# A change to a kernel

A Trainium2 kernel in Tile. Each change is traced through the code before it is run; then its result is given, and at the end why.

## The inputs

From the reference program:

~~~python
D_MODEL = 2048
BATCH = 1
SEQ = 256
DEPTH = 1
MEM_LEN = 256
CHUNK = 64
RET_HEADS = 4
RET_DK = 256
RET_DV = 256
GLA_HEADS = 4
GLA_DK = 128
GLA_DV = 256
GLA_LOWRANK = 16
GLA_TAU = 16.0
MIX_WIDTH = RET_HEADS * RET_DV + GLA_HEADS * GLA_DV
ROPE_BASE = 10000.0
MEM_HEADS = 4
MEM_HEAD_DIM = D_MODEL // MEM_HEADS
N_GROUPS = 4
EXPERTS_PER_GROUP = 8
N_EXPERTS = N_GROUPS * EXPERTS_PER_GROUP
EXPERT_FF = 512
FINE_TOP_K = 2
MOE_BLOCK = 128
LN_EPS = 1e-5
DEEPNORM_ALPHA = (2 * DEPTH) ** 0.25
DEEPNORM_BETA = (8 * DEPTH) ** -0.25
IN_SIZES = (RET_HEADS * RET_DK, RET_HEADS * RET_DK, RET_HEADS * RET_DV, RET_HEADS * RET_DV,
            GLA_HEADS * GLA_DK, GLA_HEADS * GLA_DK, GLA_HEADS * GLA_DV, GLA_HEADS * GLA_DV,
            GLA_LOWRANK)
IN_WIDTH = sum(IN_SIZES)
kernel_name = "hymba_retnet_gla_hmoe_deepnorm"
_drawn_inputs = setup_inputs
def setup_inputs(seed: int = 0) -> dict:
    key = jax.random.key(seed)
    ks = jax.random.split(key, 26)
    nrm = jax.random.normal
    L, D = DEPTH, D_MODEL
    offset = jax.random.randint(ks[2], (BATCH, 1), 0, 1024, dtype=jnp.int32)
    positions = offset + jnp.arange(SEQ, dtype=jnp.int32)[None, :]
    return {
        "x": nrm(ks[0], (BATCH, SEQ, D), jnp.float32),
        "mem": nrm(ks[1], (BATCH, MEM_LEN, D), jnp.float32),
        "positions": positions,
        "w_in": nrm(ks[3], (L, D, IN_WIDTH)) * D ** -0.5,
        "w_gla_a2": nrm(ks[4], (L, GLA_LOWRANK, GLA_HEADS * GLA_DK)) * GLA_LOWRANK ** -0.5,
        "b_gla_a": 0.1 * nrm(ks[5], (L, GLA_HEADS * GLA_DK)),
        "g_gla_norm": 1.0 + 0.02 * nrm(ks[6], (L, GLA_DV)),
        "w_mix_out": nrm(ks[7], (L, MIX_WIDTH, D)) * MIX_WIDTH ** -0.5 * DEEPNORM_BETA,
        "ln1_g": 1.0 + 0.02 * nrm(ks[8], (L, D)),
        "ln1_b": 0.02 * nrm(ks[9], (L, D)),
        "w_mq": nrm(ks[10], (L, D, D)) * D ** -0.5,
        "w_mk": nrm(ks[11], (L, D, D)) * D ** -0.5,
        "w_mv": nrm(ks[12], (L, D, D)) * D ** -0.5,
        "w_mo": nrm(ks[13], (L, D, D)) * D ** -0.5 * DEEPNORM_BETA,
        "ln2_g": 1.0 + 0.02 * nrm(ks[14], (L, D)),
        "ln2_b": 0.02 * nrm(ks[15], (L, D)),
        "w_route_group": nrm(ks[16], (L, D, N_GROUPS)) * D ** -0.5,
        "b_route_group": 0.01 * nrm(ks[17], (L, N_GROUPS)),
        "w_route_expert": nrm(ks[18], (L, D, N_EXPERTS)) * D ** -0.5,
        "b_route_expert": 0.01 * nrm(ks[19], (L, N_GROUPS, EXPERTS_PER_GROUP)),
        "w_exp_gate": nrm(ks[20], (L, N_EXPERTS, D, EXPERT_FF)) * D ** -0.5,
        "w_exp_up": nrm(ks[21], (L, N_EXPERTS, D, EXPERT_FF)) * D ** -0.5,
        "w_exp_down": nrm(ks[22], (L, N_EXPERTS, EXPERT_FF, D)) * EXPERT_FF ** -0.5 * DEEPNORM_BETA,
        "ln3_g": 1.0 + 0.02 * nrm(ks[23], (L, D)),
        "ln3_b": 0.02 * nrm(ks[24], (L, D)),
    }
def setup_inputs(seed=0):
    import zlib
    import numpy as np
    out = dict(_drawn_inputs(seed))
    spreads = {}
    factors = {'b_gla_a': 4.42,
     'g_gla_norm': 8.0,
     'b_route_group': 26.7,
     'b_route_expert': 13.577,
     'ln3_g': 8.314,
     'ln3_b': 8.186}
    for name, (base, spread) in spreads.items():
        noise = np.random.default_rng([zlib.crc32(name.encode()), seed]).standard_normal(out[name].shape)
        drawn = base * np.exp(spread * noise) if base else spread * noise
        out[name] = __import__('jax').numpy.asarray(drawn.astype(out[name].dtype))
    for name, factor in factors.items():
        out[name] = (out[name] * factor).astype(out[name].dtype)
    return out
~~~

## The kernel

This version passes the check below. Parts that the changes do not touch are left out, as marked.

~~~python
import math
from contextlib import ExitStack
import numpy as np
import concourse.bass as bass
import concourse.tile as tile
from concourse import mybir
from concourse.bass import ds
from concourse._compat import with_exitstack
F32 = mybir.dt.float32
F32R = mybir.dt.float32r
I32 = mybir.dt.int32
AF = mybir.ActivationFunctionType
OP = mybir.AluOpType
AX = mybir.AxisListType
PSUM = bass.MemoryType.PSUM
D = 2048
T = 256
EPS = 1e-5
ALPHA = 2.0 ** 0.25
NE = 32
FF = 512
CAP = 32
FIRST = 32
NU = 15
NH = 11
U0 = 11
U1 = 5
OVERFLOW = False
def bcast_rows(ap1d, n, off=0, parts=128):
    return bass.AP(tensor=ap1d.tensor, offset=ap1d.offset + off, ap=[[0, parts], [1, n]])
@with_exitstack
def layer(ctx: ExitStack, tc: tile.TileContext, a, out, dbg=None):
    nc = tc.nc
    pe, act, dve, pool, sp = nc.tensor, nc.scalar, nc.vector, nc.gpsimd, nc.sync
    cp = ctx.enter_context(tc.tile_pool(name="cp", bufs=1))
    up = ctx.enter_context(tc.tile_pool(name="up", bufs=NU))
    hp_ = ctx.enter_context(tc.tile_pool(name="hp", bufs=NH))
    sm = ctx.enter_context(tc.tile_pool(name="sm", bufs=2))
    ps = ctx.enter_context(tc.tile_pool(name="ps", bufs=4, space=PSUM))
    ctx.enter_context(tc.manual_schedule())
    if dbg is None:
        dbg = lambda *_: None
    def unit(shape, dt=F32, name="u"):
        return up.tile(shape, dt, name=name, tag="u")
    def half(shape, dt=F32, name="h"):
        return hp_.tile(shape, dt, name=name, tag="h")
    def s1(name, shape=(128, T), dt=F32):
        return sm.tile(list(shape), dt, name=name, tag="s1", bufs=6)
    def s2(name, shape=(128, 2, T), dt=F32):
        return sm.tile(list(shape), dt, name=name, tag="s2", bufs=9)
    def acc_ps(shape=(128, 512)):
        return ps.tile(list(shape), F32, name="acc", tag="acc")
    def aux_ps(shape):
        return ps.tile(list(shape), F32, name="aux", tag="aux")
    mm = pe.matmul
    x2 = a["x"][0]
    mem2 = a["mem"][0]
    w_in = a["w_in"][0]
    w_mix, w_mq, w_mk, w_mv, w_mo = (a[n][0] for n in ("w_mix_out", "w_mq", "w_mk", "w_mv", "w_mo"))
    pieces, raws, splits = [], {}, {}
    st_ = dict(loaded=0, split=0, taken=0)
    lim = dict(raw=2, u=0, h=0)
    SA = 2
    def dense_piece(w, c0, nk, ncol, k0):
        ap = w.rearrange("(k p) f -> p k f", p=128)[:, k0:k0 + nk, c0:c0 + ncol]
        def load():
            t = half([128, nk, ncol], name="wr")
            sp.dma_start(out=t, in_=ap)
            return t
        pieces.append((load, "raw", nk, ncol))
        return len(pieces) - 1
    out_ = dict(raw=0, u=0, h=0)
    def load_one():
        i = st_["loaded"]
        raws[i] = pieces[i][0]()
        out_[pieces[i][1]] += 1
        st_["loaded"] += 1
    def pump():
        while st_["loaded"] < len(pieces) and out_[pieces[st_["loaded"]][1]] < lim[pieces[st_["loaded"]][1]]:
            load_one()
    def take(i):
        while st_["loaded"] <= i:
            load_one()
        out_[pieces[i][1]] -= 1
        return raws.pop(i)
    def ensure_split(n):
        while st_["split"] < min(n, st_["ndense"]):
            i = st_["split"]
            _, _, nk, ncol = pieces[i]
            raw = take(i)
            hi = half([128, nk, ncol], F32R, name="wh")
            lo = half([128, nk, ncol], F32R, name="wl")
            act.activation(hi, raw, AF.Copy)
            dve.tensor_tensor(lo, raw, hi.bitcast(F32), op=OP.subtract)
            splits[i] = (hi, lo)
            st_["split"] += 1
            pump()
    def get_split(i):
        ensure_split(i + 1 + SA)
        pump()
        return splits.pop(i)
    bgq = []
    flags = set()
    def need(f):
        while f not in flags:
            yield False
    bgq2 = []
    def step1(queue):
        for g in list(queue):
            try:
                if next(g) is not False:
                    return True
            except StopIteration:
                queue.remove(g)
                return True
        return False
    def step():
        a = step1(bgq)
        return step1(bgq2) or a
    def drain(gens=None):
        if gens is None:
            while bgq or bgq2:
                assert step(), "background stuck"
        else:
            for g in gens:
                for r in g:
                    assert r is not False
    def l1_block(ids, xT, evac, nbg=1):
        accs = [acc_ps() for _ in range(2)]
        for q, i in enumerate(ids):
            hi, lo = get_split(i)
            for kc in range(2):
                K = 2 * q + kc
                xt = xT[K // 4][:, K % 4]
                for t in range(2):
                    xh, xl = xt[:, 0, t * 128:(t + 1) * 128], xt[:, 1, t * 128:(t + 1) * 128]
                    mm(accs[t], xh, hi[:, kc], start=(K == 0), stop=False)
                    mm(accs[t], xh, lo[:, kc], start=False, stop=False)
                    mm(accs[t], xl, hi[:, kc], start=False, stop=(K == 15))
            for _ in range(nbg):
                step()
        evac(accs)
    def l2_block(ids, xT, evac, nbg=1):
        accs = [acc_ps() for _ in range(2)]
        for q, i in enumerate(ids):
            hi, lo = get_split(i)
            for kc in range(4):
                K = q * 4 + kc
                xt = xT[K // 4][:, K % 4]
                for f in range(2):
                    wh, wl = hi[:, kc, f * 128:(f + 1) * 128], lo[:, kc, f * 128:(f + 1) * 128]
                    full = accs[f].rearrange("p (a b) -> p a b", a=2)
                    if K < 15:
                        mm(full, wh, xt, start=(K == 0), stop=False)
                        mm(accs[f][:, :T], wl, xt[:, 0], start=False, stop=False)
                    else:
                        mm(accs[f][:, :T], wl, xt[:, 0], start=False, stop=False)
                        mm(full, wh, xt, start=False, stop=True)
            for _ in range(nbg):
                step()
        evac(accs)
    def l2_sum(dst, acc, scale=None):
        t = s1("l2t")
        if scale is None:
            act.activation(t, acc[:, T:], AF.Copy)
            dve.tensor_tensor(dst, acc[:, :T], t, op=OP.add)
        else:
            act.activation(t, acc[:, T:], AF.Copy, scale=scale)
            dve.scalar_tensor_tensor(dst, acc[:, :T], scale, t, op0=OP.mult, op1=OP.add)
    def l1_ids(w, c0):
        return [dense_piece(w, c0, 2, 512, 2 * q) for q in range(8)]
    def l2_ids(w, c0):
        return [dense_piece(w, c0, 4, 256, 4 * q) for q in range(4)]
    ident = cp.tile([128, 128], F32, name="ident")
    ij = cp.tile([128, T], F32, name="ij")
    pool.iota(ij, pattern=[[1, T]], base=0, channel_multiplier=-1, allow_small_or_imprecise_dtypes=True)
    dve.tensor_scalar(ident, ij[:, :128], 0.0, None, op0=OP.is_equal)
    xtok = [unit([128, D], name=f"xtok{t}") for t in range(2)]
    for t in range(2):
        for c in range(2):
            sp.dma_start(out=xtok[t][:, c * 1024:(c + 1) * 1024],
                         in_=x2[t * 128:(t + 1) * 128, c * 1024:(c + 1) * 1024])
    eps_t = cp.tile([128, 1], F32, name="eps_t")
    pool.memset(eps_t, EPS)
    ones = cp.tile([128, 128], F32, name="ones")
    pool.memset(ones, 1.0)
    RQ, RK, RV, RG, GQ, GK, GV, GG, GL = 0, 1024, 2048, 3072, 4096, 4608, 5120, 6144, 7168
    ids = {}
    for h in range(2):
        ids["gq", h] = l2_ids(w_in, GQ + 256 * h)
        ids["gk", h] = l2_ids(w_in, GK + 256 * h)
    for b in range(2):
        ids["gv", b] = l1_ids(w_in, GV + 512 * b)
    for b in range(2):
        ids["rv", b] = l1_ids(w_in, RV + 512 * b)
    for h in range(4):
        ids["rk", h] = l2_ids(w_in, RK + 256 * h)
        ids["rq", h] = l2_ids(w_in, RQ + 256 * h)
    for b in range(2):
        ids["rg", b] = l1_ids(w_in, RG + 512 * b)
    for b in range(2):
        ids["gg", b] = l1_ids(w_in, GG + 512 * b)
    for b in range(8):
        ids["mk", b] = l2_ids(w_mk, 256 * b)
    for b in range(3):
        ids["mv", b] = l1_ids(w_mv, 512 * b)
    for b in range(4):
        ids["mix", b] = l1_ids(w_mix, 512 * b)
    ids["mv", 3] = l1_ids(w_mv, 512 * 3)
    for b in range(8):
        ids["mq", b] = l2_ids(w_mq, 256 * b)
    for b in range(4):
        ids["mo", b] = l1_ids(w_mo, 512 * b)
    st_["ndense"] = len(pieces)
    def make_T(src, dst, affine=None, eng_alt=False):
        for q in range(8):
            p = aux_ps([128, 2, T])
            for k in range(2):
                kc = 2 * q + k
                for t in range(2):
                    pe.transpose(p[:, k, t * 128:(t + 1) * 128], src[t][:, kc * 128:(kc + 1) * 128], ident)
            d = dst[q // 2][:, (q % 2) * 2:(q % 2) * 2 + 2]
            if affine is None:
                act.activation(d[:, :, 0], p, AF.Copy)
                dve.tensor_tensor(d[:, :, 1], p, d[:, :, 0].bitcast(F32), op=OP.subtract)
            else:
                g, b = affine
                f = s2("fT")
# ... lines 229 to 234 left out
    def split_T(name):
        return [unit([128, 4, 2, T], F32R, name=f"{name}{i}") for i in range(4)]
    xT = split_T("xT")
    gen = make_T(xtok, xT)
# ... lines 239 to 241 left out
    for _ in gen:
        pass
    cA = unit([128, D], name="cA")
    pos_i = cA[:, 0:T].bitcast(I32)
    pool.dma_start(pos_i, bcast_rows(a["positions"][0], T))
# ... lines 247 to 256 left out
    invf = cp.tile([128, 1], F32, name="invf")
    pool.dma_start(invf, a["inv_freq"])
    lnr = cp.tile([64, 128], F32, name="lnr")
    for i, n in enumerate(("ln1_g", "ln1_b", "ln2_g", "ln2_b")):
        pool.dma_start(lnr[16 * i:16 * i + 16], a[n].rearrange("l (k p) -> (l k) p", p=128))
    ln2g = cp.tile([128, 16], F32, name="ln2g")
    pool.dma_start(ln2g, a["ln2_g"].rearrange("l (p k) -> (l p) k", k=16))
    ln2b = cp.tile([128, 16], F32, name="ln2b")
    pool.dma_start(ln2b, a["ln2_b"].rearrange("l (p k) -> (l p) k", k=16))
    wr = cp.tile([128, 16, 36], F32, name="wr")
    pool.dma_start(wr[:, :, 0:4], a["w_route_group"][0].rearrange("(k p) f -> p k f", p=128))
    pool.dma_start(wr[:, :, 4:36], a["w_route_expert"][0].rearrange("(k p) f -> p k f", p=128))
    br = cp.tile([128, 36], F32, name="br")
    pool.dma_start(br[:, 0:4], bcast_rows(a["b_route_group"][0], 4))
    pool.dma_start(br[:, 4:36], bcast_rows(a["b_route_expert"][0].rearrange("g e -> (g e)"), 32))
    lnT = cp.tile([128, 64], F32, name="lnT")
    causal = cp.tile([128, T], F32, name="causal")
    ymask = cp.tile([128, 8, 128], mybir.dt.uint8, name="ymask")
    cB = unit([128, D], name="cB")
    sincos = cB[:, 0:512].rearrange("p (a b) -> p a b", a=2)
    Dm = cB[:, 512:2048].rearrange("p (h n) -> p h n", h=4)
    def bg_consts():
# ... lines 279 to 295 left out
        MAGIC = 12582912.0
# ... lines 297 to 305 left out
        PI = 3.1415925
# ... lines 307 to 326 left out
        yield True
    gqk = unit([128, 2, 4, T], name="gqk")
    vt, mixed = [], []
    rstat = cp.tile([128, 2, 4, 2], F32, name="rstat")
    gss = cp.tile([128, 2, 4], F32, name="gss")
    rrs = cp.tile([128, 2, 8], F32, name="rrs")
    def bg_gla():
        yield from need("consts")
        pg = aux_ps([128, 512])
        for k in range(4):
            for j in range(4):
                K = 4 * j + k
# ... lines 339 to 343 left out
        yield True
        lx = unit([128, 2, 2, 512], name="lx")
        la, ex = lx[:, 0], lx[:, 1]
        for t in range(2):
# ... lines 348 to 357 left out
        yield True
        gbE = unit([128, 2, 4, T], name="gbE")
        gb, E = gbE[:, 0], gbE[:, 1]
        for hp in range(2):
            pb = aux_ps([128, 2, T])
            for k in range(2):
                h = 2 * hp + k
                mm(pb[:, k], la[:, 0, h * 128:(h + 1) * 128], causal, start=True, stop=False)
                mm(pb[:, k, 128:], la[:, 1, h * 128:(h + 1) * 128], causal[:, :128], start=False, stop=True)
            act.activation(gb[:, 2 * hp:2 * hp + 2], pb, AF.Copy)
        yield True
        yield from need("gqk")
        dbg("gb", gb)
        gq, gk = gqk[:, 0], gqk[:, 1]
        Sa = unit([128, 3, 4, 128], name="Sa")
        S = [Sa[:, c] for c in range(3)]
        QK = [unit([128, 2, 4, T], name=f"QK{i}") for i in range(2)]
        QL = [t[:, 0] for t in QK]
        KL = [t[:, 1] for t in QK]
        levels = [1, 2, 4, 8, 16, 32, 64]
        def scores(qs, ks, mi):
            for c in range(2):
                p = aux_ps([128, 4, 128])
                for h in range(4):
                    mm(p[:, h], ks[:, h, c * 128:(c + 1) * 128], qs[:, h, c * 128:(c + 1) * 128],
                       start=True, stop=True)
                dve.copy_predicated(S[c], ymask[:, mi][:, None, :].to_broadcast([128, 4, 128]), p)
# ... lines 385 to 426 left out
        if not mixed:
            mixed.extend(unit([128, D], name=f"mixed{t}") for t in range(2))
        for hp in range(2):
            for t in range(2):
                po = aux_ps([128, 2, 256])
                for k in range(2):
# ... lines 433 to 436 left out
                    else:
                        mm(po[:, k], S[2][:, h], vt[0][:, vs], start=True, stop=False)
                        mm(po[:, k], S[1][:, h], vt[1][:, vs], start=False, stop=True)
                for k in range(2):
                    h = 2 * hp + k
# ... lines 442 to 446 left out
        g2 = sm.tile([128, 2, 4], F32, name="g2", bufs=1)
# ... lines 448 to 467 left out
    def bg_ret(h):
# ... lines 469 to 482 left out
        mm(po[:, 0], s[:, :128], vt[0][:, vs], start=True, stop=True)
        mm(po[:, 1], s[:, 128:256], vt[0][:, vs], start=True, stop=False)
        mm(po[:, 1], s[:, 256:], vt[1][:, vs], start=False, stop=True)
        for t in range(2):
            st = sm.tile([128, 6], F32, name="st", bufs=2)
# ... lines 488 to 491 left out
        if h == 3:
            r2 = sm.tile([128, 2, 4], F32, name="r2", bufs=1)
# ... lines 494 to 502 left out
    def ev_gqk(which, hp):
        def evac(accs):
            for f in range(2):
                h = 2 * hp + f
                l2_sum(gqk[:, which, h], accs[f], scale=128.0 ** -0.5 if which == 0 else None)
        return evac
    def ev_v(c0):
        def evac(accs):
            for t in range(2):
                act.activation(vt[t][:, c0:c0 + 512], accs[t], AF.Copy)
        return evac
# ... lines 514 to 536 left out
    flags.add("gqk")
    vt.extend(unit([128, D], name=f"vt{t}") for t in range(2))
    for b in range(2):
        l1_block(ids["gv", b], xT, ev_v(1024 + 512 * b))
# ... lines 541 to 547 left out
    for b in range(2):
        l1_block(ids["rg", b], xT, ev_gate(512 * b, False))
    mtok = [unit([128, D], name=f"mtok{t}") for t in range(2)]
    for t in range(2):
        sp.dma_start(out=mtok[t], in_=mem2[t * 128:(t + 1) * 128])
# ... lines 553 to 558 left out
    dbg("mixed1", mixed[1])
    kT = [unit([128, 8, T], name=f"kT{i}") for i in range(2)]
    mT = split_T("mT")
    def bg_mT():
        yield True
        yield from make_T(mixed, mT)
        pl = aux_ps([128, 64])
        pe.transpose(pl, lnr, ident[:64, :64])
        act.activation(lnT, pl, AF.Copy)
        yield True
    bgq.append(bg_mT())
    def ev_k(b):
        def evac(accs):
            for f in range(2):
                i = 2 * b + f
                l2_sum(kT[i // 8][:, i % 8], accs[f])
        return evac
    for b in range(8):
        l2_block(ids["mk", b], memT, ev_k(b))
    drain()
    vm = [unit([128, D], name=f"vm{t}") for t in range(2)]
    def ev_vm(b):
        def evac(accs):
            for t in range(2):
                act.activation(vm[t][:, 512 * b:512 * b + 512], accs[t], AF.Copy)
        return evac
    for b in range(3):
        l1_block(ids["mv", b], memT, ev_vm(b))
    h1 = [unit([128, D], name=f"h1_{t}") for t in range(2)]
    lnst = cp.tile([128, 2, 4, 6], F32, name="lnst")
    lnmv = cp.tile([128, 2, 2], F32, name="lnmv")
    lnrs = cp.tile([128, 2, 2], F32, name="lnrs")
    def load_res(b):
        xr = unit([128, 2, 1024], name="xr")
        sp.dma_start(out=xr, in_=x2.rearrange("(t p) d -> p t d", p=128)[:, :, 1024 * b:1024 * b + 1024])
        return xr
    def ev_mix(b, xr):
        def evac(accs):
            for t in range(2):
                d = h1[t][:, 512 * b:512 * b + 512]
                dve.scalar_tensor_tensor(d, xr[:, t, (b % 2) * 512:(b % 2) * 512 + 512], ALPHA, accs[t],
                                         op0=OP.mult, op1=OP.add)
                dve.bn_stats(lnst[:, t, b], d)
        return evac
    def ln_rstd():
        for t in range(2):
            dve.bn_aggr(lnmv[:, t], lnst[:, t].rearrange("p a b -> p (a b)"))
        act.activation(lnrs[:, :, 0], lnmv[:, :, 1], AF.Sqrt, bias=eps_t)
        dve.reciprocal(lnrs[:, :, 1], lnrs[:, :, 0])
    def normalize(h, on_act):
        for t in range(2):
            if t in on_act:
                nb = sm.tile([128, 1], F32, name="nb", bufs=2)
                dve.scalar_tensor_tensor(nb, lnmv[:, t, 0:1], -1.0, lnrs[:, t, 1:2], op0=OP.mult, op1=OP.mult)
                act.activation(h[t], h[t], AF.Identity, scale=lnrs[:, t, 1:2], bias=nb)
            else:
                dve.tensor_scalar(h[t], h[t], lnmv[:, t, 0:1], lnrs[:, t, 1:2], op0=OP.subtract, op1=OP.mult)
# ... lines 616 to 622 left out
    def bg_h1T():
        yield True
        yield from make_T(h1, h1T, affine=(lnT[:, 0:16], lnT[:, 16:32]))
# ... lines 626 to 628 left out
    def bg_affine(h, g1, b1):
        gt = unit([128, D], name="lng")
        bt = unit([128, D], name="lnb")
        sp.dma_start(out=gt, in_=bcast_rows(g1, D))
        sp.dma_start(out=bt, in_=bcast_rows(b1, D))
# ... lines 634 to 642 left out
    ISC = 512.0 ** -0.5
    qTs = {}
    def ev_q(b):
        h, hf = divmod(b, 2)
        def evac(accs):
            if hf == 0:
                qTs[h] = half([128, 4, T], name="qT")
            for f in range(2):
                l2_sum(qTs[h][:, 2 * hf + f], accs[f])
        return evac
    def bg_att(h):
# ... lines 654 to 660 left out
        mx = sm.tile([128, 4, 2], F32, name="mx", bufs=2)
# ... lines 662 to 695 left out
    wrg = cp.tile([128, 16, 36], F32, name="wrg")
    gsum = cp.tile([128, 2, 36], F32, name="gsum")
    def bg_router_consts():
        dve.tensor_tensor(wrg, wr, lnT[:, 32:48, None].to_broadcast([128, 16, 36]), op=OP.mult)
        dve.tensor_tensor(wr, wr, lnT[:, 48:64, None].to_broadcast([128, 16, 36]), op=OP.mult)
        yield True
        p = aux_ps([128, 2, 36])
        for s, w in ((0, wrg), (1, wr)):
            for kc in range(16):
                mm(p[:, s], ones, w[:, kc], start=(kc == 0), stop=(kc == 15))
        act.activation(gsum[:, 0], p[:, 0], AF.Copy)
        dve.tensor_tensor(gsum[:, 1], p[:, 1], br, op=OP.add)
        yield True
# ... lines 709 to 730 left out
                   start=(kc == 0), stop=(kc == 15))
        yield True
    def ev_mo(b):
        def evac(accs):
            assert "affine" in flags
            for t in range(2):
                d = h1[t][:, 512 * b:512 * b + 512]
                dve.scalar_tensor_tensor(d, d, ALPHA, accs[t], op0=OP.mult, op1=OP.add)
                dve.bn_stats(lnst[:, t, b], d)
        return evac
    wg, wu, wd = a["w_exp_gate"][0], a["w_exp_up"][0], a["w_exp_down"][0]
    eids = {}
    def gu_piece(e, q):
        def load():
            t = unit([128, 2, 2, FF], name="gu")
            for s, w in ((0, wg), (1, wu)):
                sp.dma_start(out=t[:, :, s], in_=w[e].rearrange("(p k) f -> p k f", k=16)[:, 2 * q:2 * q + 2])
            return t
        pieces.append((load, "u", 0, 0))
        return len(pieces) - 1
    def dn_piece(e, k, c):
        def load():
            t = half([128, 1024], name="dn")
            sp.dma_start(out=t, in_=wd[e][k * 128:(k + 1) * 128, c * 1024:(c + 1) * 1024])
            return t
        pieces.append((load, "h", 0, 0))
        return len(pieces) - 1
    for e in range(NE):
        eids[e] = [gu_piece(e, q) for q in range(8)], [dn_piece(e, k, c) for k in range(4) for c in range(2)]
    bgq2.append(bg_affine(h1, a["ln1_g"][0], a["ln1_b"][0]))
    bgq2.append(bg_router_consts())
    for b in range(4):
        if b == 2:
            lim["u"] = 7
        l1_block(ids["mo", b], oT, ev_mo(b))
        if b < 3:
            bgq.append(bg_router(b))
    drain()
    lim["u"], lim["h"] = U0, NH
    pump()
    h2 = h1
    for _ in bg_router(3):
        pass
    ln_rstd()
    normalize(h2, (0, 1))
    dbg("n2", h2[0])
    rt = ctx.enter_context(tc.tile_pool(name="rt", bufs=1))
    def r(shape, name):
        return rt.tile([128] + shape, F32, name=name)
    desc = r([8], "desc")
    pool.iota(desc, pattern=[[-1, 8]], base=8, channel_multiplier=0, allow_small_or_imprecise_dtypes=True)
    io1 = r([CAP], "io1")
    pool.iota(io1, pattern=[[1, CAP]], base=1, channel_multiplier=0, allow_small_or_imprecise_dtypes=True)
    ustr = r([128], "ustr")
    dve.tensor_scalar(ustr, ij[:, :128], 0.0, None, op0=OP.is_gt)
    lg = r([2, 36], "lg")
    for t in range(2):
        nm = r([1], f"nm{t}")
        dve.tensor_scalar(nm, lnmv[:, t, 0:1], -1.0, None, op0=OP.mult)
        dve.scalar_tensor_tensor(lg[:, t], gsum[:, 0], nm, pr_[t], op0=OP.mult, op1=OP.add)
        dve.scalar_tensor_tensor(lg[:, t], lg[:, t], lnrs[:, t, 1:2], gsum[:, 1], op0=OP.mult, op1=OP.add)
    dbg("lg", lg)
    def bc(ap, shape):
        return ap.to_broadcast([128] + shape)
    def softmax(dst, src, n, nm):
        m, s = r([2, 1], nm + "m"), r([2, 1], nm + "s")
        dve.tensor_reduce(m, src, axis=AX.X, op=OP.max)
        dve.tensor_tensor(dst, src, bc(m, [2, n]), op=OP.subtract)
        act.activation(dst, dst, AF.Exp)
        dve.tensor_reduce(s, dst, axis=AX.X, op=OP.add)
        dve.reciprocal(s, s)
        dve.tensor_tensor(dst, dst, bc(s, [2, n]), op=OP.mult)
    def first_max(oh, p, n, nm):
        m, k = r([2, 1], nm + "x"), r([2, 1], nm + "k")
        dve.tensor_reduce(m, p, axis=AX.X, op=OP.max)
        dve.tensor_tensor(oh, p, bc(m, [2, n]), op=OP.is_equal)
        dve.tensor_tensor(oh, oh, bc(desc[:, None, :n], [2, n]), op=OP.mult)
        dve.tensor_reduce(k, oh, axis=AX.X, op=OP.max)
        dve.tensor_tensor(oh, oh, bc(k, [2, n]), op=OP.is_equal)
        return m
    pgr, oh4 = r([2, 4], "pgr"), r([2, 4], "oh4")
    softmax(pgr, lg[:, :, 0:4], 4, "g")
    psel = first_max(oh4, pgr, 4, "g")
    fsel4, fsel = r([2, 8, 4], "fsel4"), r([2, 8], "fsel")
    dve.tensor_tensor(fsel4, lg[:, :, 4:36].rearrange("p t (g e) -> p t e g", g=4),
                      bc(oh4[:, :, None, :], [2, 8, 4]), op=OP.mult)
    dve.tensor_reduce(fsel, fsel4, axis=AX.X, op=OP.add)
    p8, o1, o2 = r([2, 8], "p8"), r([2, 8], "o1"), r([2, 8], "o2")
    softmax(p8, fsel, 8, "f")
    m1 = first_max(o1, p8, 8, "f1")
    p8b = r([2, 8], "p8b")
    dve.scalar_tensor_tensor(p8b, o1, -2.0, p8, op0=OP.mult, op1=OP.add)
    m2 = first_max(o2, p8b, 8, "f2")
    A = r([2, NE], "A")
    a8 = r([2, 8], "a8")
    dve.tensor_tensor(a8, o1, o2, op=OP.add)
    A4 = A.rearrange("p t (g e) -> p t g e", g=4)
    for t in range(2):
        dve.tensor_tensor(A4[:, t], bc(oh4[:, t, :, None], [4, 8]), bc(a8[:, t, None, :], [4, 8]), op=OP.mult)
    prk = aux_ps([128, 2, NE])
    mm(prk[:, 0], ustr, A[:, 0], start=True, stop=True)
    mm(prk[:, 1], ones, A[:, 0], start=True, stop=False)
    mm(prk[:, 1], ustr, A[:, 1], start=False, stop=True)
    rk1 = r([2, NE], "rk1")
    dve.scalar_tensor_tensor(rk1, prk, 1.0, A, op0=OP.add, op1=OP.mult)
    dbg("rk1", rk1)
    def onehot(dst, e0, n):
        for t in range(2):
            dve.tensor_tensor(dst[:, t], bc(io1[:, None, :], [n, CAP]),
                              bc(rk1[:, t, e0:e0 + n, None], [n, CAP]), op=OP.is_equal)
    GB = 4
    NB = NE // GB
    batches = [(0, 2), (2, 2)] + [(4 * b, 4) for b in range(1, NB)]
    xe = {}
    def gather(e0, n):
        P = s1("P", (128, 2, n, CAP))
        onehot(P, e0, n)
        t_ = unit([128, 16, n * CAP], name="xe")
        yield True
        m = 512 // (n * CAP)
        for q in range(16 // m):
            p = aux_ps([128, m, n * CAP])
            for k in range(m):
                for t in range(2):
                    mm(p[:, k], h2[t][:, m * q + k::16], P[:, t], start=(t == 0), stop=(t == 1))
            for k in range(m):
                kc = m * q + k
                if k % 2:
                    act.activation(t_[:, kc], p[:, k], AF.Identity, scale=ln2g[:, kc:kc + 1], bias=ln2b[:, kc:kc + 1])
                else:
                    dve.tensor_scalar(t_[:, kc], p[:, k], ln2g[:, kc:kc + 1], ln2b[:, kc:kc + 1],
                                      op0=OP.mult, op1=OP.add)
            yield True
        for i in range(n):
            xe[e0 + i] = t_[:, :, i * CAP:(i + 1) * CAP]
    for _ in gather(*batches[0]):
        pass
    W = r([2, NE], "W")
    den, w8, w8b = r([2, 1], "den"), r([2, 8], "w8"), r([2, 8], "w8b")
    dve.tensor_tensor(den, m1, m2, op=OP.add)
    dve.reciprocal(den, den)
    dve.tensor_tensor(den, den, psel, op=OP.mult)
    dve.tensor_tensor(m1, m1, den, op=OP.mult)
    dve.tensor_tensor(m2, m2, den, op=OP.mult)
    dve.tensor_tensor(w8, o1, bc(m1, [2, 8]), op=OP.mult)
    dve.tensor_tensor(w8b, o2, bc(m2, [2, 8]), op=OP.mult)
    dve.tensor_tensor(w8, w8, w8b, op=OP.add)
    W4 = W.rearrange("p t (g e) -> p t g e", g=4)
    for t in range(2):
        dve.tensor_tensor(W4[:, t], bc(oh4[:, t, :, None], [4, 8]), bc(w8[:, t, None, :], [4, 8]), op=OP.mult)
    dbg("W", W)
    pct = aux_ps([128, NE])
    mm(pct, ones, A[:, 0], start=True, stop=False)
    mm(pct, ones, A[:, 1], start=False, stop=True)
    cmx, thr, nov = r([1], "cmx"), r([8], "thr"), r([1], "nov")
    dve.tensor_reduce(cmx, pct, axis=AX.X, op=OP.max)
    pool.iota(thr, pattern=[[CAP, 8]], base=FIRST, channel_multiplier=0, allow_small_or_imprecise_dtypes=True)
    dve.tensor_scalar(thr, thr, cmx, None, op0=OP.is_lt)
    dve.tensor_reduce(nov, thr, axis=AX.X, op=OP.add)
    nit = rt.tile([128, 1], I32, name="nit")
    dve.tensor_scalar(nit, nov, float(NE), None, op0=OP.mult)
    cur = r([2], "cur")
    pool.memset(cur[:, 0:1], 0.0)
    pool.memset(cur[:, 1:2], float(FIRST))
    ioe = r([NE], "ioe")
    pool.iota(ioe, pattern=[[1, NE]], base=0, channel_multiplier=0, allow_small_or_imprecise_dtypes=True)
    def overflow():
        n = nc.values_load(nit[0:1, 0:1], min_val=0, max_val=8 * NE,
                           skip_runtime_bounds_check_because="a sum of eight comparisons times NE")
        with tc.For_i(0, n, 1) as i:
            e = i % NE
            sel, rs, ws, ge = r([NE], "osel"), r([2, 1], "ors"), r([2, 1], "ows"), r([1], "oge")
            jk = r([2, NE], "ojk")
            dve.tensor_scalar(sel, ioe, cur[:, 0:1], None, op0=OP.is_equal)
            for dst, src in ((rs, rk1), (ws, W)):
                dve.tensor_tensor(jk, src, bc(sel[:, None, :], [2, NE]), op=OP.mult)
                dve.tensor_reduce(dst, jk, axis=AX.X, op=OP.add)
            dve.tensor_scalar(rs, rs, cur[:, 1:2], None, op0=OP.subtract)
            oP, oG = r([2, CAP], "oP"), r([2, CAP], "oG")
            for t in range(2):
                dve.tensor_scalar(oP[:, t], ov1, rs[:, t], None, op0=OP.is_equal)
                dve.tensor_scalar(oG[:, t], oP[:, t], ws[:, t], None, op0=OP.mult)
            dve.tensor_scalar(cur[:, 0:1], cur[:, 0:1], 1.0, None, op0=OP.add)
            dve.tensor_scalar(ge, cur[:, 0:1], float(NE), None, op0=OP.is_ge)
            for k, v in ((0, -float(NE)), (1, float(CAP))):
                dve.scalar_tensor_tensor(cur[:, k:k + 1], ge, v, cur[:, k:k + 1], op0=OP.mult, op1=OP.add)
            px = aux_ps([128, 16, CAP])
            for kc in range(16):
                for t in range(2):
                    mm(px[:, kc], h2[t][:, kc::16], oP[:, t], start=(t == 0), stop=(t == 1))
            ox = s2("ox", (128, 16, CAP))
            for kc in range(16):
                dve.tensor_scalar(ox[:, kc], px[:, kc], ln2g[:, kc:kc + 1], ln2b[:, kc:kc + 1],
                                  op0=OP.mult, op1=OP.add)
            pt = aux_ps([CAP, T])
            for t in range(2):
                pe.transpose(pt[:, t * 128:(t + 1) * 128], oG[:, t], ident)
            oGT = s1("oGT", (CAP, T))
            act.activation(oGT, pt, AF.Copy)
            pg = acc_ps([128, 256])
            for q in range(8):
                w = unit([128, 2, 2, FF], name="gu")
                for s, ww in ((0, wg), (1, wu)):
                    sp.dma_start(out=w[:, :, s], in_=ww[ds(e, 1)].rearrange("o (p k) f -> p (o k) f", k=16)[:, 2 * q:2 * q + 2])
                for k in range(2):
                    kc = 2 * q + k
                    for j in range(4):
                        mm(pg[32 * j:32 * j + 32].rearrange("p (a b) -> p a b", a=2),
                           ox[:, kc], w[:, k, :, 128 * j:128 * j + 128], start=(kc == 0), stop=(kc == 15))
            sg = sm.tile([128, 128], F32, name="esg", tag="e", bufs=6)
            act.activation(sg, pg[:, :128], AF.Silu)
            hh = sm.tile([128, 128], F32, name="ehh", tag="e", bufs=6)
            dve.tensor_tensor(hh, pg[:, 128:], sg, op=OP.mult)
            ph = aux_ps([128, 128])
            pe.transpose(ph, hh, ident)
            hht = sm.tile([128, 128], F32, name="eht", tag="e", bufs=6)
            act.activation(hht, ph, AF.Copy)
            py = acc_ps()
            for k in range(4):
                w = unit([128, D], name="dn")
                sp.dma_start(out=w, in_=wd[ds(e, 1)].rearrange("o (k p) f -> p (o k) f", p=128)[:, k])
                for j in range(4):
                    mm(py[32 * j:32 * j + 32], hht[:, 32 * k:32 * k + 32], w[:, 512 * j:512 * j + 512],
                       start=(k == 0), stop=(k == 3))
            oy = unit([CAP, D], name="oy")
            for j in range(4):
                act.activation(oy[:, 512 * j:512 * j + 512], py[32 * j:32 * j + 32], AF.Copy)
            for t in range(2):
                for c in range(4):
                    p = aux_ps([128, 512])
                    mm(p, oGT[:, t * 128:(t + 1) * 128], oy[:, c * 512:(c + 1) * 512], start=True, stop=True)
                    d = fo[t][:, c * 512:(c + 1) * 512]
                    dve.tensor_tensor(d, d, p, op=OP.add)
    ov1 = r([CAP], "ov1")
    pool.iota(ov1, pattern=[[1, CAP]], base=1, channel_multiplier=0, allow_small_or_imprecise_dtypes=True)
    GT = {}
    def bg_gt(g):
        P = s1("Pg", (128, 2, GB, CAP))
        onehot(P, g * GB, GB)
        for t in range(2):
            dve.tensor_tensor(P[:, t], P[:, t], bc(W[:, t, g * GB:(g + 1) * GB, None], [GB, CAP]), op=OP.mult)
        yield True
        p = aux_ps([128, T])
        for t in range(2):
            pe.transpose(p[:, t * 128:(t + 1) * 128], P[:, t], ident)
        GT[g] = s1("GT")
        act.activation(GT[g], p, AF.Copy)
        yield True
    fo = []
    def bg_resid():
        fo.extend(unit([128, D], name=f"fo{t}") for t in range(2))
        gt = unit([128, D], name="lng")
        bt = unit([128, D], name="lnb")
        sp.dma_start(out=gt, in_=bcast_rows(a["ln2_g"][0], D))
        sp.dma_start(out=bt, in_=bcast_rows(a["ln2_b"][0], D))
        yield True
        yield True
        for t in range(2):
            dve.scalar_tensor_tensor(fo[t], h2[t], ALPHA, gt, op0=OP.mult, op1=OP.mult)
            yield True
            dve.scalar_tensor_tensor(fo[t], bt, ALPHA, fo[t], op0=OP.mult, op1=OP.add)
            yield True
    ys = {}
    def combine(g):
        yield from bg_gt(g)
        y = ys.pop(g)
        last = g == NB - 1
        for t in range(2):
            for c in range(4):
                p = aux_ps([128, 512])
                mm(p, GT[g][:, t * 128:(t + 1) * 128], y[:, c * 512:(c + 1) * 512], start=True, stop=True)
                d = fo[t][:, c * 512:(c + 1) * 512]
                dve.tensor_tensor(d, d, p, op=OP.add)
                if last:
                    dve.bn_stats(lnst[:, t, c], d)
                if c % 2 and not last:
                    yield True
    def get_raw(i):
        t = take(i)
        pump()
        return t
    for e in range(NE):
        b, s = divmod(e, GB)
        nxt = [x for x in batches[1:] if (x[0] == e + 2 or (x[0] > 3 and x[0] == e + 3))]
        for x in nxt:
            bgq.append(gather(*x))
        gu_ids, dn_ids = eids[e]
        pg = acc_ps([128, 256])
        for q in range(8):
            w = get_raw(gu_ids[q])
            for k in range(2):
                kc = 2 * q + k
                for j in range(4):
                    mm(pg[32 * j:32 * j + 32].rearrange("p (a b) -> p a b", a=2),
                       xe[e][:, kc], w[:, k, :, 128 * j:128 * j + 128],
                       start=(kc == 0), stop=(kc == 15))
            if e or q > 3:
                step()
        if e == 0:
            lim["u"] = U1
            bgq.append(bg_resid())
        sg = sm.tile([128, 128], F32, name="esg", tag="e", bufs=6)
        act.activation(sg, pg[:, :128], AF.Silu)
        hh = sm.tile([128, 128], F32, name="ehh", tag="e", bufs=6)
        dve.tensor_tensor(hh, pg[:, 128:], sg, op=OP.mult)
        step()
        pt = aux_ps([128, 128])
        pe.transpose(pt, hh, ident)
        hht = sm.tile([128, 128], F32, name="eht", tag="e", bufs=6)
        act.activation(hht, pt, AF.Copy)
        py = acc_ps()
        for k in range(4):
            for c in range(2):
                w = get_raw(dn_ids[2 * k + c])
                for j in range(2):
                    mm(py[64 * c + 32 * j:64 * c + 32 * j + 32], hht[:, 32 * k:32 * k + 32],
                       w[:, 512 * j:512 * j + 512], start=(k == 0), stop=(k == 3))
        if s == 0:
            ys[b] = unit([128, D], name="ys")
        for j in range(4):
            src, dst = py[32 * j:32 * j + 32], ys[b][32 * s:32 * s + 32, 512 * j:512 * j + 512]
            if j % 2:
                act.activation(dst, src, AF.Copy)
            else:
                dve.tensor_copy(dst, src)
        if s == GB - 1:
            bgq.append(combine(b))
    if OVERFLOW:
        overflow()
    g3 = unit([128, D], name="g3")
    b3 = unit([128, D], name="b3")
    sp.dma_start(out=g3, in_=bcast_rows(a["ln3_g"][0], D))
    sp.dma_start(out=b3, in_=bcast_rows(a["ln3_b"][0], D))
    drain()
    ln_rstd()
    for c in range(4):
        for t in range(2):
            d = fo[t][:, c * 512:(c + 1) * 512]
            sl = slice(c * 512, (c + 1) * 512)
            dve.scalar_tensor_tensor(d, d, lnmv[:, t, 0:1], g3[:, sl], op0=OP.subtract, op1=OP.mult)
            dve.scalar_tensor_tensor(d, d, lnrs[:, t, 1:2], b3[:, sl], op0=OP.mult, op1=OP.add)
            sp.dma_start(out=out[0, t * 128:(t + 1) * 128, sl], in_=d)
_INS = ["x", "mem", "positions", "w_in", "w_gla_a2", "b_gla_a", "g_gla_norm", "w_mix_out", "ln1_g", "ln1_b",
        "w_mq", "w_mk", "w_mv", "w_mo", "ln2_g", "ln2_b", "w_route_group", "b_route_group", "w_route_expert",
        "b_route_expert", "w_exp_gate", "w_exp_up", "w_exp_down", "ln3_g", "ln3_b"]
def _consts():
    half = 128
    f = np.float32(10000.0) ** (-np.arange(half, dtype=np.float32) / np.float32(half))
    return {"inv_freq": f.astype(np.float32).reshape(128, 1)}
def kernel(**inputs):
    import concourse.bacc as bacc
    from concourse.bass_utils import run_bass_kernel_spmd
    nc = bacc.Bacc("TRN2", target_bir_lowering=False, num_devices=1)
    arrays, aps = {}, {}
    feed = {n: np.ascontiguousarray(inputs[n]) for n in _INS}
    feed.update(_consts())
    for n, v in feed.items():
        arrays[f"in_{n}"] = v
        aps[n] = nc.dram_tensor(f"in_{n}", v.shape, mybir.dt.from_np(v.dtype), kind="ExternalInput").ap()
    out = nc.dram_tensor("out_0", (1, T, D), F32, kind="ExternalOutput").ap()
    with tile.TileContext(nc) as tc:
        layer(tc, aps, out)
    r = run_bass_kernel_spmd(nc, [arrays], core_ids=[0])
    return r.results[0]["out_0"]
~~~

## The check

Each version is built for the chip and then run in the instruction-level simulator with its race detector on. The run must end, and the outputs must be finite and agree with the reference within bounds. A version can fail by a data race, a semaphore race, a deadlock, NaN or inf, wrong values, a read of memory that it has not written, or a refusal by the build. The simulator fills memory that was never written with NaN and refuses most reads of bytes that still belong to an earlier tile. Tile gives a tile its slot at its first write; tiles of one tag take their slots in the order in which the code first writes them, while other ready work may be reordered; a deadlock over slots is found when the kernel is built. The race detector takes semaphore waits and drains, with what follows from them, as order. Queue order serves between TensorE's matmuls and transposes, except in the row-tile case below; on another engine it does not order a compute instruction's write after an earlier compute instruction's read, whatever the distance. It also counts as data races, when nothing orders them, two engines on one PSUM bank and 32-partition quadrant, reads included; two matmuls from different row tiles of one tiling mode into one bank and quadrant; and two Pool instructions in which different Q7 cores both read or both write the same 16 partitions, the cores being counted from each operand's start partition. A wait on an engine's compute instruction covers its earlier compute instructions. Most reads of SBUF or PSUM bytes last written under another tensor's name are refused, padding included.

## Change 1, to the kernel above

~~~diff
--- before.py
+++ after.py
@@ -25,7 +25,7 @@
 NH = 11
 U0 = 11
 U1 = 5
-OVERFLOW = False
+OVERFLOW = True
 def bcast_rows(ap1d, n, off=0, parts=128):
     return bass.AP(tensor=ap1d.tensor, offset=ap1d.offset + off, ap=[[0, parts], [1, n]])
 @with_exitstack
@@ -928,8 +928,9 @@
             oGT = s1("oGT", (CAP, T))
             act.activation(oGT, pt, AF.Copy)
             pg = acc_ps([128, 256])
+            ws4 = [unit([128, D], name="ow") for _ in range(4)]
             for q in range(8):
-                w = unit([128, 2, 2, FF], name="gu")
+                w = ws4[q % 4].rearrange("p (k s f) -> p k s f", k=2, s=2)
                 for s, ww in ((0, wg), (1, wu)):
                     sp.dma_start(out=w[:, :, s], in_=ww[ds(e, 1)].rearrange("o (p k) f -> p (o k) f", k=16)[:, 2 * q:2 * q + 2])
                 for k in range(2):
@@ -947,7 +948,7 @@
             act.activation(hht, ph, AF.Copy)
             py = acc_ps()
             for k in range(4):
-                w = unit([128, D], name="dn")
+                w = ws4[k]
                 sp.dma_start(out=w, in_=wd[ds(e, 1)].rearrange("o (k p) f -> p (o k) f", p=128)[:, k])
                 for j in range(4):
                     mm(py[32 * j:32 * j + 32], hht[:, 32 * k:32 * k + 32], w[:, 512 * j:512 * j + 512],
~~~

### Trace

1. The hunks in order.
- `OVERFLOW = True` makes `overflow()` build, and run between the expert loop and `g3`. It brings in `values_load`, a `For_i`, new `rt` tiles, and tags u, s1, s2, e, acc and aux.
- `ws4`: four `[128, D]` units of tag u, allocated once per trip.
- The gate/up weights go into `ws4[q % 4]`, viewed as `[128,2,2,512]`.
- The down weights go into `ws4[k]`.

2. Trip count. `thr` = 32, 64, …, 256, `nov` counts thresholds below `cmx`, and `nit = nov*32`. There are 512 assignments over 32 experts, a mean of 16.
- The scaled biases have spread 0.267 (group) and 0.136 (expert) against logits of spread about 1, so the largest count is near 30 and may be above 32.
- The passing version has no overflow pass. With a count above 32, `onehot` matches no slot and that token's contribution is dropped.
- So either `cmx` ≤ 32 and n = 0, or the drop lies within bounds and n = 32. Both cases are traced.
- `nit` is written by DVE as int32 from an exact 0 or 32, before the load.

3. Slots of tag u (15) at loop entry. Is there room?
- `h2` holds 2 and `fo` holds 2.
- `combine(b)` is appended at `s == 3` and advanced by `step()`. Each expert after the first makes 9 steps. `gather` of 4 experts has m = 4, so 5 yields and a stop. `combine` has 2 + 4 yields and a stop. Each `gather` of 4 experts is queued twice (`x[0] == e + 3`, then `x[0] == e + 2`), so that is at most 19 steps in the 36 of a batch.
- So `combine(6)` finishes during experts 28 to 31. `combine(7)` is appended after e = 31 and is still pending, so `ys[7]` holds 1.
- All `gu` pieces and `xe` tiles have their last readers before the loop.
- Inside the loop `ws4` takes 4 and `oy` takes 1. The total is 10 of 15, and `g3`, `b3` come later.
- The unchanged form would have asked for 13 units inside. The reuse removes that demand.

4. PSUM slots inside the body.
- acc: `pg` and `py`, 2 of 4.
- aux: `px`, `pt`, `ph` and eight `p`, 11 tiles over 4 slots. Each has its last reader written before the allocation four later: `px` is read by the `ox` loop, `pt` by the `oGT` copy, `ph` by the `hht` copy, each `p` by its add.
- No aux tile of `combine(7)` is open, because that generator has not started. No slot cycle forms.

5. Reuse of `ws4`, run by hand.
- q = 0..3 write tiles 0..3. The view is 2·2·512 = 2048 = D, and the two DMAs (s = 0, 1) cover disjoint halves and together the whole tile.
- q = 4 rewrites `ws4[0]` after the kc = 0, 1 matmuls read it. It is the same tile object, so the write-after-read edge is tracked, and q = 7 on `ws4[3]` is the same case.
- The down load `w = ws4[k]` overwrites all 2048 columns after the q = 4+k matmuls. The bytes are read under the name `ow` that wrote them.

6. Matmul flags.
- `px[:, kc]` groups share one bank (16·32·4 = 2048 B) but close in turn. t = 0 starts and t = 1 adds before the next start, so only finished groups lose their bits.
- `pg[32j:32j+32]` and `py[32j:32j+32]` each own a quadrant. The Trainium skill, PSUM page, makes groups in different quadrants of one bank independent.
- All K = 128 matmuls use full rows. The K = 32 matmul `mm(p, oGT…, oy…)` reads from partition 0 and has its own PSUM tile, so no two row tiles share a bank.

7. Values, if n = 32.
- `cur` starts at (0, 32). Trip 0 selects expert 0 with `rs` = rank − 32, matched against `ov1` = 1..32. Unassigned tokens give −32 and match nothing.
- Trip 31 raises `cur[0]` to 32, `ge` = 1, and `cur` becomes (0, 64), in step with `e = i % NE`.
- The `(p k)` layout with k = 16 agrees with `h2[t][:, kc::16]` and `ln2g`. `hht[:, 32k:32k+32]` holds FF block k, and `wd` with `(k p)` matches it.
- `py` quadrant j holds columns 512j, copied to `oy` on partitions 0 to 31.
- The adds into `fo` come before `combine(7)`, whose `bn_stats` therefore sees the full sum.

8. First writes and operands.
- `ov1`, `ioe` and `cur` are written before the call, and `fo` is filled by `bg_resid` early in the expert loop.
- `ox` is 2048 B, the s2 size. `oGT` is 1024 B, within s1.
- Each DVE op has at most one PSUM input, and its SBUF inputs all start at partition 0.
- `rt` gains `osel`, `ojk`, `oP`, `oG` at 128, 256, 256, 256 B plus three small tiles, about 1 KiB. The total is not formed here.
- Whether a dynamic loop with `ds(e, 1)` builds under `manual_schedule` the Trainium skill does not say.

9. Weighing. No fault is certain in the printed lines. A build refusal over the dynamic loop or the added 1 KiB is possible but unshown, and ranks above a slot deadlock, which step 3 counts out. The riskiest new access is the reload of `ws4[0]` at q = 4 while matmuls read it. `w = ws4[q % 4].rearrange(...)` closes it by keeping the accesses on one tracked tile. The forecast is a pass.

Verdict before the run: it passes the check (chance of passing: 62 in 100).

### Result

The version passed the check.

## Why change 1 passed

A near version deadlocked:

~~~text
DeadlockException: Deadlock detected!
Tile gu_12502 (needed by I-12413, BassTileLoopBlock from kernel.py::900) is waiting for a slot of tag 'u' of pool 'up' (bufs=15); only 5 of that tag's slots are held (by fo0_7217, fo1_7218, h1_0_4336, h1_1_4337, ys_12014), but this control-flow block can't start until as many are free as its body uses.
If the tiles on a line above must be live at the same time, raise bufs= for their tag or give some of them another tag.
  line 1091, in kernel: with tile.TileContext(nc) as tc:
~~~

From that version to this one:

~~~diff
--- before.py
+++ after.py
@@ -929,6 +929,7 @@
             act.activation(oGT, pt, AF.Copy)
             pg = acc_ps([128, 256])
+            ws4 = [unit([128, D], name="ow") for _ in range(4)]
             for q in range(8):
-                w = unit([128, 2, 2, FF], name="gu")
+                w = ws4[q % 4].rearrange("p (k s f) -> p k s f", k=2, s=2)
                 for s, ww in ((0, wg), (1, wu)):
                     sp.dma_start(out=w[:, :, s], in_=ww[ds(e, 1)].rearrange("o (p k) f -> p (o k) f", k=16)[:, 2 * q:2 * q + 2])
@@ -948,5 +949,5 @@
             py = acc_ps()
             for k in range(4):
-                w = unit([128, D], name="dn")
+                w = ws4[k]
                 sp.dma_start(out=w, in_=wd[ds(e, 1)].rearrange("o (k p) f -> p (o k) f", p=128)[:, k])
                 for j in range(4):
~~~

The place most likely to break is the slot count of tag `u` (`NU = 15`) at the `tc.For_i` in `overflow()`. The deciding rule comes from the message: the block "can't start until as many are free as its body uses".

The message lists five held slots: `fo0_7217`, `fo1_7218`, `h1_0_4336`, `h1_1_4337` and `ys_12014`, which leaves 10 free. In the near version the body allocates eight `gu`, four `dn` and one `oy`, 13 tiles of tag `u`. That exceeds 10, and `gu_12502` waits for ever. The same lines stand in the original kernel, where `OVERFLOW = False` kept them from being built.

`ws4 = [unit([128, D], name="ow") for _ in range(4)]` cuts the demand to four `ow` plus `oy`, 5 of the 10 free. `w = ws4[q % 4].rearrange(...)` and `w = ws4[k]` allocate nothing, and each reload is a write to the same tile after its matmul readers, which Tile orders.

By the same count of allocations the body's 11 `aux` tiles (`px`, `pt`, `ph`, eight `p`) exceed 4 slots, yet the build passed. The message does not say why. No run shows whether the body executed on these inputs, and the chip is not run.

The trace in hindsight. The forecast was right. Step 3 decided it: five held units, five more inside, 10 of 15, against 13 for the unchanged form. The message confirms those five names. Step 2's choice between n = 0 and n = 32 is too narrow: a count above 64 would give n = 64 or more, and no printed line excludes it.

Step 4 cleared `aux` by reuse inside the body, an argument that would also have cleared the deadlocked `gu` tiles; the pass settles `aux`, not that step. Step 2's "largest count is near 30" was a guess, and the result does not show whether n was 0 or a multiple of 32. Step 8 left the space total open; the pass settles that doubt and the build of the loop with `ds(e, 1)`.

To carry over. When a change enables or edits a `tc.For_i` body, count every tile the body allocates under a tag and compare it with `bufs` minus the tiles of that tag still live at loop entry: an excess is a warning, which for tag `u` here was a deadlock and for tag `aux` was not. Early last readers inside the body did not lower the demand for tag `u` here.
